# A change to a kernel

A Trainium2 kernel in Tile. Each change is traced through the code before it is run; then its result is given, and at the end why.

## The inputs

From the reference program:

~~~python
D_MODEL = 1024
BATCH = 1
SEQ = 2048
DEPTH = 2
GRID_W = 64
CTX_LEN = 256
D_CHUNK = D_MODEL // 4
D_ATTN = D_MODEL // 2
D_LRU = D_MODEL // 4
D_MIX = D_CHUNK + D_ATTN + D_LRU
CHUNK = 128
A_GROUPS = 4
A_GDIM = D_CHUNK // A_GROUPS
HEAD_DIM = 64
N_HEADS = D_ATTN // HEAD_DIM
N_KV_HEADS = N_HEADS // 4
GQA_GROUP = N_HEADS // N_KV_HEADS
D_KV = N_KV_HEADS * HEAD_DIM
Q_BLOCK = 128
ROPE_THETA = 10000.0
LRU_BLOCKS = 4
LRU_BDIM = D_LRU // LRU_BLOCKS
CONV_W = 4
LRU_C = 8.0
N_DIR = 2
IN_SPLITS = (D_CHUNK, D_CHUNK, D_CHUNK,
             D_ATTN, D_KV, D_KV, D_ATTN,
             D_LRU, D_LRU)
IN_OFFSETS = tuple(int(s) for s in np.cumsum(IN_SPLITS)[:-1])
D_IN = int(sum(IN_SPLITS))
ALPHA = (2.0 * DEPTH) ** 0.25
BETA = (8.0 * DEPTH) ** -0.25
LN_EPS = 1e-6
RMS_EPS = 1e-6
kernel_name = "hybrid_parallel_groups_dit_block"
_first_inputs = setup_inputs
_narrow_inputs = setup_inputs
~~~

The reference program's inputs, by name, type and shape:

~~~text
x: float32 [1, 2048, 1024]
c: float32 [1, 1024]
ctx: float32 [1, 256, 1024]
c_ctx: float32 [1024]
w_ada: float32 [2, 1024, 3072]
b_ada: float32 [2, 3072]
w_in: float32 [2, 1024, 2560]
a_norm_g: float32 [2, 256]
a_norm_b: float32 [2, 256]
a_ws: float32 [2, 4, 128, 128]
a_bs: float32 [2, 4, 128]
q_norm_g: float32 [2, 64]
k_norm_g: float32 [2, 64]
conv_w: float32 [2, 4, 256]
conv_b: float32 [2, 256]
lru_wr: float32 [2, 2, 4, 64, 64]
lru_br: float32 [2, 2, 256]
lru_wi: float32 [2, 2, 4, 64, 64]
lru_bi: float32 [2, 2, 256]
lru_lam: float32 [2, 2, 256]
w_o: float32 [2, 1024, 1024]
ln_g: float32 [2, 1024]
ln_b: float32 [2, 1024]
~~~

## The kernel

This version passes the check below. Parts that the changes do not touch are left out, as marked.

~~~python
import math
from contextlib import ExitStack
from types import SimpleNamespace
import concourse.bass as bass
import concourse.tile as tile
from concourse import mybir
from concourse._compat import with_exitstack
F32 = mybir.dt.float32
F16 = mybir.dt.float16
BF16 = mybir.dt.bfloat16
I32 = mybir.dt.int32
AF = mybir.ActivationFunctionType
OP = mybir.AluOpType
AX = mybir.AxisListType.X
PSUM = bass.MemoryType.PSUM
DRAM = bass.MemoryType.DRAM
D = 1024
KC = 8
SEQ = 2048
CTX = 256
TB = 256
NB = 1 + SEQ // TB
NKT = (CTX + SEQ) // 128
D_IN = 2560
ALPHA = (2.0 * 2) ** 0.25
LN_EPS = 1e-6
RMS_EPS = 1e-6
WS = 256.0
def rows_bcast(src, n, parts=128):
    return bass.AP(tensor=src.tensor, offset=src.offset, ap=[[0, parts], [1, n]])
class Router:
    def __init__(self, open_pool, groups):
        self.by = {}
        for i, tags in enumerate(groups):
            pool = open_pool(i)
            for t in tags.split():
                self.by[t] = pool
    def tile(self, shape, dtype, name, tag=None, bufs=None):
        kw = {} if bufs is None else {"bufs": bufs}
        return self.by[tag or name].tile(shape, dtype, name=name, tag=tag or name, **kw)
# ... lines 41 to 46 left out
):
    nc = tc.nc
    DEPTH = w_in.shape[0]
    V, S, G, T = nc.vector, nc.scalar, nc.gpsimd, nc.tensor
    cst = ctx.enter_context(tc.tile_pool(name="cst", bufs=1))
    dr = ctx.enter_context(tc.tile_pool(name="dr", bufs=1, space=DRAM))
    idF = cst.tile([128, 128], F32, name="idF")
    idH = cst.tile([128, 128], F16, name="idH")
    nhalf = cst.tile([128, 32], F32, name="nhalf")
    vcs = cst.tile([128, KC, 2], F32, name="vcs")
    adaT = [[cst.tile([128, KC, 2], F32, name=f"adaT{l}{j}") for j in range(2)] for l in range(DEPTH)]
    gate_d = [dr.tile([2, D], F32, name=f"gate_d{l}") for l in range(DEPTH)]
    x1_d = dr.tile([SEQ, D], F32, name="x1_d")
    c1_d = dr.tile([CTX, D], F32, name="c1_d")
    KK = cst.tile([128, 2, NKT, 128], F16, name="KK")
    KB = cst.tile([65, 2, NKT, 128], F16, name="KB")
    VX = cst.tile([128, NKT, 2, 130], F16, name="VX")
    MZ = [cst.tile([128, 2, 65], F16, name=f"MZ{i}") for i in range(3)]
    def rsq(pool, dst, src, scale, eps, n):
        t = pool.tile([128, n], F32, name="rsq_t", tag=f"rsq{n}", bufs=2)
        G.tensor_scalar(t, src, scale, eps, op0=OP.mult, op1=OP.add)
        G.tensor_tensor(dst, t, nhalf[:, :n], op=OP.pow)
    def consts_late():
        V.memset(nhalf, -0.5)
        V.tensor_copy(idH, idF)
        V.memset(VX[:, :, :, 128:129], 1.0)
        for m in MZ:
            V.memset(m, 0.0)
        G.memset(KB[64:65], 1.0)
    def ada_start():
        with tc.tile_pool(name="c0", bufs=1) as p, tc.tile_pool(name="c0p", bufs=1, space=PSUM) as pp:
            craw = p.tile([16, 128], F32, name="craw")
# ... lines 79 to 81 left out
            for j in range(2):
                for k in range(KC):
                    w = p.tile([128, 2, 512], F32, name=f"wada{j}{k}")
# ... lines 85 to 88 left out
            for j in range(2):
                bt = p.tile([2, D], F32, name=f"bt{j}")
                nc.scalar.dma_start(bt, rows_bcast(b_ada[0, j * D:(j + 1) * D], D, 2))
                bts.append(bt)
            iot = p.tile([128, 128], I32, name="iot")
# ... lines 94 to 96 left out
            cps = pp.tile([128, 2, KC], F32, name="cps")
            T.transpose(cps.rearrange("p i k -> p (i k)"), craw, idF[:16, :16])
            V.tensor_copy(vcs, cps.rearrange("p i k -> p k i"))
            for j in range(2):
                acc = pp.tile([2, 2, 512], F32, name=f"acc{j}")
# ... lines 102 to 104 left out
                row = p.tile([2, D], F32, name=f"row{j}")
                V.scalar_tensor_tensor(row, acc.rearrange("p a b -> p (a b)"), float(j), bts[j],
                                       op0=OP.add, op1=OP.add)
                tp = pp.tile([128, KC, 2], F32, name=f"tp{j}")
# ... lines 109 to 111 left out
    GRP = {"uv": (0, 512), "ag": (512, 512), "kv": (1024, 512), "bg": (1536, 512), "cc": (2048, 512)}
    def load_w(l, g, pool, stage):
        c0, w = GRP[g]
        wh = pool.tile([128, KC, w], F16, name=f"wh_{g}")
        wl = pool.tile([128, KC, w], F16, name=f"wl_{g}")
# ... lines 117 to 126 left out
    def open_ahead(l):
        def op(i):
            return wst.enter_context(tc.tile_pool(name=f"pre{l}_{i}", bufs=1, side="right", reuse_waits="tile"))
        pre[l] = Router(op, ["wh_cc wl_cc", "xhp xlp",
                             "gqk gsw ang anb lwh lwl wsh wsl pc sp t0 t1 t2 t3"][:3])
    def setup(l, stile, ptile, q):
# ... lines 133 to 140 left out
        gqk = K.gqk = pool.tile([128, 2, 64], F32, "gqk")
        q.dma_start(gqk[:, 0], rows_bcast(q_norm_g[l], 64))
        q.dma_start(gqk[:, 1], rows_bcast(k_norm_g[l], 64))
        K.ang = pool.tile([128, 256], F32, "ang")
        q.dma_start(K.ang, rows_bcast(a_norm_g[l], 256))
        K.anb = pool.tile([128, 256], F32, "anb")
# ... lines 147 to 153 left out
        pc = K.pc = pool.tile([128, 26], F32, "pc")
# ... lines 155 to 158 left out
        gsw = K.gsw = pool.tile([128, 2, 2, 2, 16], F32, "gsw")
# ... lines 160 to 163 left out
        sp = K.sp = pool.tile([128, 4], F32, "sp")
        t0, t1, t2, t3 = (pool.tile([128, 4], F32, f"t{i}") for i in range(4))
        S.activation(t0, pc[:, 0:4], AF.Abs)
        S.activation(t0, t0, AF.Exp, scale=-1.0)
        yield
        V.tensor_scalar(t1, t0, 2.0, None, op0=OP.add)
        V.reciprocal(t1, t1)
        V.tensor_tensor(t1, t1, t0, op=OP.mult)
        V.tensor_tensor(t2, t1, t1, op=OP.mult)
# ... lines 173 to 178 left out
        V.tensor_tensor(t3, t3, t1, op=OP.mult)
        V.tensor_scalar(t3, t3, 2.0, None, op0=OP.mult)
        V.tensor_scalar(t0, pc[:, 0:4], -1.0, 0.0, op0=OP.mult, op1=OP.max)
        V.tensor_tensor(t3, t3, t0, op=OP.add)
        V.tensor_scalar(sp, t3, 8.0, None, op0=OP.mult)
# ... lines 184 to 186 left out
        wsh = K.wsh = pool.tile([128, 4, 128], F16, "wsh")
        V.tensor_copy(wsh.rearrange("p g q -> p (g q)"), wsp)
        wsl = K.wsl = pool.tile([128, 4, 128], F16, "wsl")
        V.tensor_tensor(wsl.rearrange("p g q -> p (g q)"), wsp, wsh.rearrange("p g q -> p (g q)"),
                        op=OP.subtract)
        lwh = K.lwh = pool.tile([128, 2, 2, 2, 128], F16, "lwh")
        lwl = K.lwl = pool.tile([128, 2, 2, 2, 128], F16, "lwl")
# ... lines 194 to 206 left out
    def pump(gens, n):
        while n and gens:
            try:
                next(gens[0])
                n -= 1
            except StopIteration:
                gens.pop(0)
    def layer(l):
# ... lines 215 to 218 left out
        QSd = [dr.tile([128, 8, TB], F16, name=f"QSd{l}_{b}") for b in range(NB)]
        SBd = [dr.tile([128, 2, 512], F32, name=f"SBd{l}_{b}") for b in range(NB)]
        YAd = [dr.tile([128, 2, 2, TB], F16, name=f"YAd{l}_{b}") for b in range(NB)]
        YCd = [dr.tile([128, 2, 2, TB], F16, name=f"YCd{l}_{b}") for b in range(NB)]
        LRd = [dr.tile([4, 128, 2, TB], F32, name=f"LRd{l}_{b}") for b in range(NB)]
        full = lambda b: b > 0 or not last
        ysc = lambda b: 2.0 ** -4 if b else 2.0 ** -8
        lp = lctx.enter_context(tc.tile_pool(name=f"lp{l}", bufs=1))
        hbl = [None, None]
        hbc = lp.tile([128, 2], F32, name="hbc")
        def z_phase():
            st = ExitStack()
            def op(i):
                return st.enter_context(tc.tile_pool(name=f"z{l}_{i}", bufs=1, reuse_waits="tile"))
            def pop(i):
                return st.enter_context(tc.tile_pool(name=f"zps{l}_{i}", bufs=1, space=PSUM, reuse_waits="tile"))
# ... lines 235 to 238 left out
            K = SET[l]
# ... lines 240 to 242 left out
            def stage():
                t = stg[cnt[0] % len(stg)]
                cnt[0] += 1
                return zp.tile([128, 512], F32, name="wf", tag=t, bufs=dep.get(t, 1))
            order = ["cc", "ag", "kv", "uv", "bg"]
            def ada_gate():
                for h in range(2):
                    ps = pp.tile([2, 512], F32, name="gtp", tag="zps", bufs=4)
                    c0 = 2 * D + h * 512
                    for k in range(KC):
                        w = zp.tile([128, 512], F32, name="wga", tag="xm", bufs=2)
# ... lines 254 to 256 left out
                    bt = zp.tile([2, 512], F32, name="gbt", tag="sbg")
# ... lines 258 to 260 left out
            W = Wt[l]
            rxb = [None] * NB
            hfl = [None, None]
            def lru(b):
                n = TB
                rx = rxb[b]
                xr = zp.tile([128, 2, n], F32, name="xr", tag="xr")
# ... lines 268 to 274 left out
                xrh = zp.tile([128, 2, n], F16, name="xrh", tag="xrh")
                V.tensor_copy(xrh, xr)
                xrl = zp.tile([128, 2, n], F16, name="xrl", tag="xrl")
# ... lines 278 to 280 left out
                for d in range(2):
                    gt = []
                    for gi in range(2):
                        ps = pp.tile([128, 2, n], F32, name="gps", tag="zc", bufs=2)
                        g = zp.tile([128, 2, n], F32, name=f"gt{gi}", tag=f"gt{gi}", bufs=1 + gi)
# ... lines 286 to 299 left out
                    th = zp.tile([128, 2, n], F32, name="th", tag="th")
                    S.activation(th, r, AF.Tanh)
                    a = zp.tile([128, 2, n], F32, name="lra", tag="lra", bufs=2)
# ... lines 303 to 309 left out
                    if d == 0:
                        h = r
                        hc = zp.tile([128, 2], F32, name="hc", tag="hc", bufs=2)
# ... lines 313 to 332 left out
            IW = 1.0 / WS
            xT = {}
            side, sets, late = [], [], []
            def start(g):
                if next(g, 0) is None:
                    side.append(g)
            def tick():
                for g in list(side):
                    if next(g, 0) == 0:
                        side.remove(g)
            def prep(b):
                ci = 0 if b else 1
                src = x_src[(b - 1) * TB:b * TB] if b else c_src
                xh = zp.tile([128, KC, n], F16, name="xh", tag="xh", bufs=2)
                xl = zp.tile([128, KC, n], F16, name="xl", tag="xl", bufs=2)
                xn = {}
                def xload(h):
                    for t in range(2):
                        xt = zp.tile([128, 512], F32, name="xn", tag="xn", bufs=3)
                        nc.sync.dma_start(xt, src[t * 128:(t + 1) * 128, h * 512:(h + 1) * 512])
                        xn[t, h] = xt
# ... lines 354 to 356 left out
                for k2 in range(KC // 2):
# ... lines 358 to 360 left out
                    tr = pp.tile([128, 2, n], F32, name="tr", tag="tr", bufs=2)
                    xm = zp.tile([128, 2, n], F32, name="xm", tag="xm", bufs=2)
# ... lines 363 to 374 left out
            def nat(xT_b, t, g, c0=0):
                xh, xl = xT_b
                wh, wl = W[g]
                w = 512 - c0
                ps = pp.tile([128, 512], F32, name="zps", tag="zps", bufs=4)
                ts = slice(t * 128, (t + 1) * 128)
                for k in range(KC):
                    T.matmul(ps[:, :w], xh[:, k, ts], wh[:, k, c0:], start=(k == 0), stop=False)
                    T.matmul(ps[:, :w], xh[:, k, ts], wl[:, k, c0:], start=False, stop=False)
                    T.matmul(ps[:, :w], xl[:, k, ts], wh[:, k, c0:], start=False, stop=(k == KC - 1))
                return ps
            def gmlp(b, uv, sag):
                mv = zp.tile([128, 2, 2], F32, name="mv", tag="mv")
                for t in range(2):
                    s6 = zp.tile([128, 6], F32, name="s6", tag="s6", bufs=2)
                    V.bn_stats(s6, uv[:, t, 256:512])
                    V.bn_aggr(mv[:, t], s6)
                rv = zp.tile([128, 2], F32, name="rv", tag="rv")
# ... lines 393 to 399 left out
                vhl = zp.tile([128, 2, 2, 256], F16, name="vhl", tag="vhl")
# ... lines 401 to 406 left out
                ga = pp.tile([128, 4, 2, 64], F32, name="ga", tag="zps", bufs=4)
# ... lines 408 to 418 left out
                yt = pp.tile([128, 2, n], F32, name="yt", tag="tr", bufs=2)
# ... lines 420 to 422 left out
                ya = zp.tile([128, 2, 2, n], F16, name="ya", tag="vhl")
# ... lines 424 to 426 left out
            def heads(b, qk, ss):
                h0 = 0 if full(b) else 8
                nh = 10 - h0
                rs = zp.tile([128, 2, 10], F32, name="rs", tag="rs")
                rt = zp.tile([128, 2, 10], F32, name="rt", tag="rt")
# ... lines 432 to 434 left out
                if full(b):
                    QS = zp.tile([128, 8, n], F16, name="QS", tag="QS")
                kcs, qcs = [], []
                for t in range(2):
# ... lines 439 to 441 left out
                    t1 = zp.tile([128, 10, 64], F32, name="t1", tag="t1")
# ... lines 443 to 446 left out
                    else:
                        rp = zp.tile([128, 2, 64], F32, name="rp", tag="rp")
                        r0 = (b - 1) * TB + t * 128
                        nc.sync.dma_start(rp, rope[r0:r0 + 128])
                        ct = zp.tile([128, 2, 64], F32, name="ct", tag="ct")
                        G.tensor_tensor(ct, rp[:, 0:1].to_broadcast([128, 2, 64]), K.gqk, op=OP.mult)
                        sn = zp.tile([128, 2, 64], F32, name="sn", tag="sn")
                        G.tensor_tensor(sn, rp[:, 1:2].to_broadcast([128, 2, 64]),
                                        K.gsw.rearrange("p a h s f -> p a (h s f)"), op=OP.mult)
                        t2 = zp.tile([128, 10, 64], F32, name="t2", tag="t2")
# ... lines 457 to 467 left out
                    kc = zp.tile([128, 2, 3, 64], F16, name="kc", tag="kc", bufs=2)
# ... lines 469 to 471 left out
                    if full(b):
                        qc = zp.tile([128, 8, 2, 64], F16, name="qc", tag="qc", bufs=2)
# ... lines 474 to 478 left out
                for t in range(2):
# ... lines 480 to 483 left out
                    kp = pp.tile([128, 2, 2, 128], F16, name="kp", tag="tr", bufs=2)
# ... lines 485 to 489 left out
                    if full(b):
                        qp = pp.tile([128, 8, 128], F16, name="qp", tag="tr", bufs=2)
# ... lines 492 to 496 left out
            def block(b, bi):
# ... lines 498 to 500 left out
                rx = zp.tile([128, 2, n + 3], F32, name="rx", tag="rx", bufs=2)
                rxb[b] = rx
                sg = zp.tile([128, 2, n], F32, name="sg", tag="sbg")
                wh, wl = W["cc"]
                for cc in range(4 if full(b) else 2):
                    ps = pp.tile([128, n], F32, name="cps", tag="zc", bufs=2)
# ... lines 507 to 532 left out
                qk = [zp.tile([128, 10, 64], F32, name=f"qk{t}", tag="qk", bufs=2) for t in range(2)]
                ss = zp.tile([128, 2, 10], F32, name="ss", tag="ss")
                if full(b):
                    sag = zp.tile([128, 2, 256], F32, name="sag", tag="sag", bufs=2)
# ... lines 537 to 544 left out
                for t in range(2):
                    kt = 2 * b + t
                    c0 = 0 if full(b) else 256
                    ps = nat(xTb, t, "kv", c0)
                    o = 256 - c0
                    S.copy(qk[t][:, (4 if full(b) else 8):10].rearrange("p a b -> p (a b)"), ps[:, 0:o + 128])
                    pv = ps[:, o + 128:o + 256].rearrange("p (a b) -> p a b", b=64)
                    S.activation(VX[:, kt, :, 64:128], pv, AF.Copy, scale=IW)
                    V.scalar_tensor_tensor(VX[:, kt, :, 0:64], pv, IW, VX[:, kt, :, 64:128],
                                           op0=OP.mult, op1=OP.subtract)
                    sq = zp.tile([128, 10, 64], F32, name="sq", tag="t1")
                    S.activation(sq[:, h0:], qk[t][:, h0:], AF.Square)
                    V.tensor_reduce(ss[:, t, h0:], sq[:, h0:], axis=AX, op=OP.add)
                    tick()
                start(heads(b, qk, ss))
                if full(b):
                    uv = zp.tile([128, 2, 512], F32, name="uv", tag="uv")
                    for t in range(2):
                        ps = nat(xTb, t, "uv")
                        S.activation(uv[:, t], ps, AF.Gelu_apprx_tanh, scale=IW)
                        tick()
                    start(gmlp(b, uv, sag))
                    pump(late, 100)
                    for t in range(2):
                        sbg = zp.tile([128, 512], F32, name="sbg", tag="sbg")
                        ps = nat(xTb, t, "bg")
                        S.activation(sbg, ps, AF.Silu, scale=IW)
                        nc.sync.dma_start(SBd[b][:, t], sbg)
                        tick()
            border = list(range(NB)) if full(0) else [1, 0] + list(range(2, NB))
            with tc.manual_schedule(engines={nc.tensor.engine}):
                if border[0] in xpre:
                    xT[border[0]] = xpre.pop(border[0])
                else:
                    pump([prep(border[0])], 100)
                if l == 0:
                    pump([load_w(l, "cc", pre[l], stage)], 100)
                    sets.append(setup(l, lambda sh, dt, nm: zp.tile(sh, dt, nm, tag="xm", bufs=2),
                                      lambda sh, dt, nm: pp.tile(sh, dt, nm, tag="tr", bufs=2), nc.scalar))
# ... lines 584 to 589 left out
                else:
                    start(late[0])
                for bi, b in enumerate(border):
                    if l == 0 and bi == 1:
                        start(ada_gate())
                    block(b, bi)
                    while bi + 1 < NB and border[bi + 1] not in xT:
                        tick()
                while side:
                    tick()
            st.close()
        def att_phase():
            st = ExitStack()
            def op(i):
                return st.enter_context(tc.tile_pool(name=f"a{l}_{i}", bufs=1, reuse_waits="tile"))
            def pop(i):
                return st.enter_context(tc.tile_pool(name=f"aps{l}_{i}", bufs=1, space=PSUM, reuse_waits="tile"))
            p = Router(op, ["aQS aQB", "P Pl", "asb wad brow pxn pxm pm ol rc", "yB yt aya ayc", "OH OL",
                            "gB lng lnb r xw st6 amv arv anm rsq1"])
            pp = Router(pop, ["stp", "pv", "sps", "mm"])
            OH = p.tile([128, KC, D], F16, name="OH")
            OL = p.tile([128, KC, D], F16, name="OL")
            gB = p.tile([128, 2, D], F32, name="gB")
            lng = p.tile([128, D], F32, name="lng")
            lnb = p.tile([128, D], F32, name="lnb")
            PE, DV, PO = range(3)
            vt = [0.0, 0.0, 0.0]
            def use(e, cost):
                vt[e] = max(vt[e], vt[PE]) + cost
            def less_busy(cv, cg):
                v = max(vt[DV], vt[PE]) + cv <= max(vt[PO], vt[PE]) + cg
                use(DV if v else PO, cv if v else cg)
                return V if v else G
            def lru_back(p):
                items = [(b, cc) for b in ([0] if full(0) else []) + list(range(NB - 1, 0, -1)) for cc in range(2)]
                lrs = {}
                def ld(b, cc):
                    lr = lrs[b, cc] = p.tile([128, 4, TB], F32, name="lr", tag="lr", bufs=2)
                    na = 4 if b else 3
                    nc.sync.dma_start(lr[:, 0:na], LRd[b][0:na, :, cc].rearrange("a p t -> p a t"))
                ld(*items[0])
                for i, (b, cc) in enumerate(items):
                    if i + 1 < len(items):
                        ld(*items[i + 1])
                    yield
                    lr = lrs.pop((b, cc))
                    if b == 0:
                        hb = lr[:, 2]
                    else:
                        hb = p.tile([128, TB], F32, name="hb", tag=f"hb{cc}", bufs=2)
                        V.tensor_tensor_scan(hb[:, ::-1], lr[:, 2, ::-1], lr[:, 3, ::-1], hbl[cc],
                                             op0=OP.mult, op1=OP.add)
                        hbl[cc] = hb[:, 0:1]
                        use(DV, 0.35)
                    yield
                    G.tensor_tensor(lr[:, 0], lr[:, 0], hb, op=OP.add)
                    G.tensor_tensor(lr[:, 0], lr[:, 0], lr[:, 1], op=OP.mult)
                    use(PO, 1.4)
                    yield
                    yc = p.tile([128, 2, TB], F16, name="yc", tag="yc", bufs=2)
                    S.activation(yc[:, 0], lr[:, 0], AF.Copy, scale=ysc(b))
                    yield
                    V.scalar_tensor_tensor(yc[:, 1], lr[:, 0], ysc(b), yc[:, 0], op0=OP.mult, op1=OP.subtract)
                    use(DV, 0.33)
                    nc.sync.dma_start(YCd[b][:, :, cc], yc)
            def wo_prep():
                wfs = {}
                def ld(k):
                    wfs[k] = p.tile([128, D], F32, name="wof", tag="xw", bufs=2)
                    nc.sync.dma_start(wfs[k], w_o[l, k * 128:(k + 1) * 128])
                ld(0)
                ld(1)
                nc.sync.dma_start(gB[:, 0], rows_bcast(gate_d[l][0], D))
                if full(0):
                    nc.sync.dma_start(gB[:, 1], rows_bcast(gate_d[l][1], D))
                nc.sync.dma_start(lng, rows_bcast(ln_g[l], D))
                nc.sync.dma_start(lnb, rows_bcast(ln_b[l], D))
                for _ in range(3):
                    yield
                for k in range(KC):
                    S.activation(OH[:, k], wfs[k], AF.Copy, scale=WS)
                    yield
                    for q in range(2):
                        qs = slice(q * 512, (q + 1) * 512)
                        V.scalar_tensor_tensor(OL[:, k, qs], wfs[k][:, qs], WS, OH[:, k, qs],
                                               op0=OP.mult, op1=OP.subtract)
                        use(DV, 0.6)
                        yield
                    if k + 2 < KC:
                        ld(k + 2)
                G.tensor_scalar(gB[:, 0], gB[:, 0], 2.0 ** -4, 1.0, op0=OP.mult, op1=OP.mult)
                use(PO, 1.0)
            units = [(b, h) for b in range(1, NB) for h in range(8)]
            if full(0):
                first = [(0, h) for h in range(8)]
                m = len(units) - 8
                units = (units[:m + 4] + first[0:3] + units[m + 4:m + 5] + first[3:6] + units[m + 5:m + 6]
                         + first[6:8] + units[m + 6:])
            blk, sbs, yas = {}, {}, {}
            def load(b):
                QS = p.tile([128, 8, TB], F16, name="aQS", tag="aQS", bufs=2)
                nc.sync.dma_start(QS, QSd[b])
                QB = p.tile([65, 8, TB], F16, name="aQB", tag="aQB", bufs=2)
                nc.sync.dma_start(QB[0:64], QSd[b][0:64])
                blk[b] = (QS, QB)
            def load_sb(b):
                sb = p.tile([128, 2, 512], F32, name="asb", tag="asb", bufs=2)
                nc.sync.dma_start(sb, SBd[b])
                sbs[b] = sb
            def load_ya(b):
                ya = p.tile([128, 2, 2, TB], F16, name="aya", tag="aya", bufs=2)
                nc.sync.dma_start(ya, YAd[b])
                yc = p.tile([128, 2, 2, TB], F16, name="ayc", tag="ayc", bufs=2)
                nc.sync.dma_start(yc, YCd[b])
                yas[b] = (ya, yc)
            def maxp(u):
                b, h = units[u]
                if h == 0:
                    load(b)
                QS, QB = blk[b]
                kv = h // 4
                nk = CTX + SEQ if b else CTX
                mz = MZ[u % 3]
                for t in range(2):
                    pm = p.tile([128, 5], F32, name="pm", tag="pm", bufs=4)
                    i = 0
                    for k0 in range(0, nk, 512):
                        w = min(512, nk - k0)
                        ps = pp.tile([128, 512], F32, name="sps", tag="sps", bufs=3)
                        T.matmul(ps[:, :w], QS[:, h, t * 128:(t + 1) * 128],
                                 KK[:, kv].rearrange("p a b -> p (a b)")[:, k0:k0 + w], start=True, stop=True)
                        V.tensor_reduce(pm[:, i:i + 1], ps[:, :w], axis=AX, op=OP.max)
                        use(PE, w / 2370)
                        use(DV, 0.06 + w / 960)
                        i += 1
                        if i < 5 or t == 0:
                            yield
                    V.tensor_reduce(mz[:, t, 64:65], pm[:, :i], axis=AX, op=OP.max, negate=True)
                    use(DV, 0.08)
                for _ in range(5):
                    yield
                mp = pp.tile([65, TB], F32, name="mp", tag="sps", bufs=3)
                for t in range(2):
                    T.matmul(mp[:, t * 128:(t + 1) * 128], mz[:, t], idH, start=True, stop=True)
                S.copy(QB[64:65, h], mp[64:65])
            def ada_pe(l2):
                for j in (1, 0, 2):
                    for h in range(2):
                        c0 = j * D + h * 512
                        acc = pp.tile([2, 512], F32, name="acc", tag="mm", bufs=1)
                        brow = p.tile([128, 512], F32, name="brow", tag="brow")[0:2]
                        nc.sync.dma_start(brow, rows_bcast(b_ada[l2, c0:c0 + 512], 512, 2))
                        ws = {}
                        def ld(k):
                            ws[k] = p.tile([128, 512], F32, name="wad", tag="wad", bufs=3)
                            nc.sync.dma_start(ws[k], w_ada[l2, k * 128:(k + 1) * 128, c0:c0 + 512])
                        for k in range(3):
                            ld(k)
                        yield
                        yield
                        for k in range(KC):
                            T.matmul(acc, vcs[:, k], ws[k], start=(k == 0), stop=(k == KC - 1))
                            use(PE, 0.86)
                            if k + 3 < KC:
                                ld(k + 3)
                            yield
                        V.scalar_tensor_tensor(brow, acc, float(j == 1), brow, op0=OP.add, op1=OP.add)
                        use(DV, 0.6)
                        if j == 2:
                            nc.sync.dma_start(gate_d[l2][:, h * 512:(h + 1) * 512], brow)
                            yield
                            continue
                        yield
                        yield
                        tp = pp.tile([128, 4, 2], F32, name="atp", tag="sps", bufs=3)
                        for k in range(4):
                            T.transpose(tp[:, k], brow[:, k * 128:(k + 1) * 128], idF[:2, :2])
                        V.tensor_copy(adaT[l2][j][:, 4 * h:4 * h + 4], tp)
            def prep_ahead(l2, b, pool):
                xh = pool.tile([128, KC, TB], F16, name="xhp")
                xl = pool.tile([128, KC, TB], F16, name="xlp")
                for t in range(2):
                    ts = slice(t * 128, (t + 1) * 128)
                    xt = p.tile([128, D], F32, name="pxn", tag="pxn")
                    r0 = (b - 1) * TB + t * 128
                    nc.sync.dma_start(xt, x1_d[r0:r0 + 128])
                    for _ in range(4):
                        yield
                    for q in range(2):
                        tr = pp.tile([128, 4, 128], F32, name="ptr", tag="sps", bufs=3)
                        xm = p.tile([128, 4, 128], F32, name="pxm", tag="pxm")
# ... lines 781 to 783 left out
                        for i in range(4):
                            k = 4 * q + i
                            S.activation(xm[:, i], tr[:, i], AF.Identity, bias=adaT[l2][0][:, k, 0:1],
                                         scale=adaT[l2][1][:, k, 0:1])
                        yield
                        ks = slice(4 * q, 4 * q + 4)
                        G.tensor_scalar(xh[:, ks, ts], xm, 1.0, 1.0, op0=OP.mult, op1=OP.mult)
                        use(PO, 0.5)
                        yield
                        V.tensor_tensor(xl[:, ks, ts], xm, xh[:, ks, ts], op=OP.subtract)
                        use(DV, 0.6)
                        yield
                xpre[b] = (xh, xl)
            def load_w_ahead(l2, g, pool):
                c0, w = GRP[g]
                wh = pool.tile([128, KC, w], F16, name=f"wh_{g}")
                wl = pool.tile([128, KC, w], F16, name=f"wl_{g}")
                Wt[l2][g] = (wh, wl)
                ws = {}
                def ld(k):
                    ws[k] = p.tile([128, 512], F32, name="wfp", tag="wad", bufs=3)
                    nc.sync.dma_start(ws[k], w_in[l2, k * 128:(k + 1) * 128, c0:c0 + w])
                ld(0)
                ld(1)
                for k in range(KC):
# ... lines 809 to 811 left out
                    yield
                    S.activation(wh[:, k], ws[k], AF.Copy, scale=WS)
                    yield
                    V.scalar_tensor_tensor(wl[:, k], ws[k], WS, wh[:, k], op0=OP.mult, op1=OP.subtract)
                    use(DV, 0.6)
            yBs, pvs, pls, exps = {}, {}, {}, []
            wos, lnq, outs, done = [], [], [], set()
            tail = [0]
            def scores(u, j):
                b, h = units[u]
                QS, QB = blk[b]
                kv = h // 4
                if j == 0 and h == 0:
                    load_sb(b)
                if j == 0 and h == 7:
                    load_ya(b)
                ps = pp.tile([128, 2, TB], F32, name="stp", tag="stp", bufs=2)
                for i in range(2):
                    kt = 2 * j + i
                    T.matmul(ps[:, i], KK[:, kv, kt], QS[:, h], start=True, stop=False)
                    T.matmul(ps[:, i], KB[:, kv, kt], QB[:, h], start=False, stop=True)
                use(PE, 0.44)
                P = p.tile([128, 2, TB], F32, name="P", tag="P", bufs=PB)
                S.activation(P, ps, AF.Exp)
                exps.append((u, j, P))
            def low():
                u, j, P = exps.pop(0)
                Ph = P.bitcast(BF16).rearrange("p i (t c) -> p i t c", c=2)[:, :, :, 1]
                Pl = p.tile([128, 2, TB], F16, name="Pl", tag="Pl", bufs=PB - 1)
                less_busy(0.6, 1.23).tensor_tensor(Pl, P, Ph, op=OP.subtract)
                pls[u, j] = (Ph, Pl)
            def attend(u, j):
                b, h = units[u]
                kv = h // 4
                npr = NKT // 2 if b else 1
                if j == 0:
                    pvs[u] = pp.tile([128, 2, 130], F32, name="pv", tag="pv", bufs=2)
                pv = pvs[u]
                Ph, Pl = pls.pop((u, j))
                for i in range(2):
                    kt = 2 * j + i
                    for t in range(2):
                        ts = slice(t * 128, (t + 1) * 128)
                        first = j == 0 and i == 0 and t == 0
                        end = j == npr - 1 and i == 1 and t == 1
                        T.matmul(pv[:, t, 0:129], Ph[:, i, ts], VX[:, kt, kv, 0:129], start=first,
                                 stop=False, skip_group_check=True)
                        T.matmul(pv[:, t, 64:129], Pl[:, i, ts], VX[:, kt, kv, 64:129], start=False,
                                 stop=end, skip_group_check=True)
                use(PE, 0.35)
                if j == npr - 1:
                    outs.append(head_out(u))
            def head_out(u):
                b, h = units[u]
                pv = pvs.pop(u)
                ol = p.tile([128, 2, 64], F32, name="ol", tag="ol", bufs=2)
                S.copy(ol, pv[:, :, 0:64])
                yield
                sb = sbs[b]
                if h == 0:
                    yBs[b] = p.tile([128, 2, 512], F32, name="yB", tag="yB", bufs=2)
                yB = yBs[b]
                rc = p.tile([128, 2], F32, name="rc", tag="rc", bufs=2)
                V.reciprocal(rc, pv[:, :, 128])
                V.tensor_tensor(ol, ol, pv[:, :, 64:128], op=OP.add)
                for t in range(2):
                    hs = slice(h * 64, (h + 1) * 64)
                    V.scalar_tensor_tensor(yB[:, t, hs], ol[:, t], rc[:, t:t + 1], sb[:, t, hs],
                                           op0=OP.mult, op1=OP.mult)
                use(DV, 0.7)
                if h == 7:
                    wos.append(wo(b))
            def wo(b):
                yB = yBs.pop(b)
                blk.pop(b)
                sbs.pop(b)
                ya, yc = yas.pop(b)
                ci = 0 if b else 1
                src = x_src[(b - 1) * TB:b * TB] if b else c_src
                dst = x_dst[(b - 1) * TB:b * TB] if b else c1_d
                yt = p.tile([128, 2, 4, TB], F16, name="yt", tag="yt", bufs=1)
                def ptile(shape, name):
                    if not tail[0]:
                        return pp.tile(shape, F32, name=name, tag="mm", bufs=1)
                    tail[0] += 1
                    return pp.tile(shape, F32, name=name, tag="sps", bufs=3)
                xts = []
                for t in range(2):
                    xt = p.tile([128, D], F32, name="xt", tag="xw", bufs=2)
# ... lines 901 to 904 left out
                for c2 in range(2):
                    ps = ptile([128, 2, TB], "ytp")
                    for i in range(2):
                        for t in range(2):
                            cc = 2 * c2 + i
                            T.transpose(ps[:, i, t * 128:(t + 1) * 128], yB[:, t, cc * 128:(cc + 1) * 128], idF)
                    use(PE, 0.44)
                    cs = slice(2 * c2, 2 * c2 + 2)
                    S.activation(yt[:, 0, cs], ps, AF.Copy, scale=ysc(b))
                    yield
                    V.scalar_tensor_tensor(yt[:, 1, cs], ps, ysc(b), yt[:, 0, cs], op0=OP.mult, op1=OP.subtract)
                    use(DV, 0.6)
                    yield
                    yield
                def chunk(hl, k, ts):
                    if k < 2:
                        return ya[:, hl, k, ts]
                    if k < 6:
                        return yt[:, hl, k - 2, ts]
                    return yc[:, hl, k - 6, ts]
                for t in range(2):
                    ts = slice(t * 128, (t + 1) * 128)
                    xt = xts[t]
                    r = p.tile([128, D], F32, name="r", tag="r", bufs=2)
                    st6 = p.tile([128, 2, 6], F32, name="st6", tag="st6", bufs=2)
                    for nh in range(2):
                        ns = slice(nh * 512, (nh + 1) * 512)
                        ps = ptile([128, 512], "wops")
                        for k in (0, 1, 6, 7, 2, 3, 4, 5):
                            T.matmul(ps, chunk(0, k, ts), OH[:, k, ns], start=(k == 0), stop=False)
                            T.matmul(ps, chunk(0, k, ts), OL[:, k, ns], start=False, stop=False)
                            T.matmul(ps, chunk(1, k, ts), OH[:, k, ns], start=False, stop=(k == 5))
                            use(PE, 0.65)
                            yield
                        V.tensor_tensor(r[:, ns], ps, gB[:, ci, ns], op=OP.mult)
                        V.scalar_tensor_tensor(r[:, ns], xt[:, ns], ALPHA, r[:, ns], op0=OP.mult, op1=OP.add)
                        use(DV, 1.2)
                        yield
                        V.bn_stats(st6[:, nh], r[:, ns])
                        use(DV, 0.6)
                        yield
                    lnq.append(affine(b, t, r, st6, dst[ts]))
            def affine(b, t, r, st6, dst):
                mv = p.tile([128, 2], F32, name="amv", tag="amv", bufs=2)
                V.bn_aggr(mv, st6)
                use(DV, 0.1)
                yield
                rv = p.tile([128, 1], F32, name="arv", tag="arv", bufs=2)
                rsq(p, rv, mv[:, 1:2], 1.0, LN_EPS, 1)
                use(PO, 0.7)
                yield
                yield
                nm = p.tile([128, 1], F32, name="anm", tag="anm", bufs=2)
                V.tensor_scalar(nm, mv[:, 0:1], rv, -1.0, op0=OP.mult, op1=OP.mult)
                use(DV, 0.13)
                yield
                for q in range(4):
                    qs = slice(q * 256, (q + 1) * 256)
                    S.activation(r[:, qs], r[:, qs], AF.Identity, bias=nm, scale=rv)
                    yield
                    e = less_busy(0.4, 0.79)
                    e.tensor_tensor(r[:, qs], r[:, qs], lng[:, qs], op=OP.mult)
                    yield
                    e = less_busy(0.4, 0.79)
                    e.tensor_tensor(r[:, qs], r[:, qs], lnb[:, qs], op=OP.add)
                    yield
                nc.sync.dma_start(dst, r)
                if t:
                    done.add(b)
            LAG = 3
            PB = 5
            steps = [(u, j) for u, (b, h) in enumerate(units) for j in range(NKT // 2 if b else 1)]
            mx = [maxp(u) for u in range(len(units))]
            def upto(u):
                while len(units) - len(mx) <= u and mx:
                    try:
                        next(mx[0])
                    except StopIteration:
                        mx.pop(0)
            class Rate:
                def __init__(self, rate):
                    self.rate, self.due = rate, 0.0
                def __call__(self, gens):
                    self.due += self.rate
                    n = int(self.due)
                    self.due -= n
                    pump(gens, n)
            begin, need = {}, {}
            for s, (u, j) in enumerate(steps):
                begin.setdefault(u, s)
            total = 0
            for u, (b, h) in enumerate(units):
                total += 14 if b else 7
                need[u] = total + 1
            pumped, due = need[1], 0.0
            def pace(s):
                nonlocal pumped, due
                u0 = steps[s][0]
                rate = 0.0
                for u in range(u0 + 1, min(u0 + 5, len(units))):
                    rate = max(rate, (need[u] - pumped) / max(begin[u] - 2 - s, 1))
                due += rate
                n = int(due)
                due -= n
                pumped += n
                pump(mx, n)
            rights = ExitStack()
            lrp = rights.enter_context(tc.tile_pool(name=f"lr{l}", bufs=1, side="right", reuse_waits="tile"))
            def ahead():
                rights.close()
                if last:
                    return
                while adas or 1 not in done:
                    yield
                open_ahead(l + 1)
                for g in (prep_ahead(l + 1, 1, pre[l + 1]), load_w_ahead(l + 1, "cc", pre[l + 1]),
                          setup(l + 1, lambda sh, dt, nm: p.tile(sh, dt, nm, tag="wad", bufs=3),
                                lambda sh, dt, nm: pp.tile(sh, dt, nm, tag="sps", bufs=3), nc.sync)):
                    for a in g:
                        yield
            backs, preps, later = [lru_back(lrp)], [wo_prep()], [ahead()]
            adas = [] if last else [ada_pe(l + 1)]
            rwo, rln, rback, rprep, rlater = (Rate(x) for x in (0.8, 0.5, 1.6, 0.6, 0.6))
            with tc.manual_schedule(engines={nc.tensor.engine, nc.vector.engine, nc.scalar.engine,
                                             nc.gpsimd.engine}):
                upto(1)
                for s in range(len(steps) + LAG):
                    if s < len(steps):
                        u, j = steps[s]
                        if j == 0:
                            upto(u)
                        scores(u, j)
                        pace(s)
                    for g in list(outs):
                        pump([g], 1)
                    outs[:] = [g for g in outs if g.gi_frame is not None]
                    if len(exps) > 1 or s >= len(steps):
                        if exps:
                            low()
                    if s >= LAG:
                        attend(*steps[s - LAG])
                    rwo(wos)
                    rln(lnq)
                    if adas:
                        pump(adas, 1)
                        if s == 70:
                            pump(adas, 1000)
                    rback(backs)
                    rprep(preps)
                    if s == 60:
                        pump(backs, 1000)
                        pump(preps, 1000)
                    if s > 60:
                        rlater(later)
                pump(outs, 100)
                pump(later, 10000)
                tail[0] = 1
                while wos or lnq:
                    pump(wos, 1)
                    pump(lnq, 1)
            st.close()
        z_phase()
# ... lines 1067 to 1069 left out
    SET = [SimpleNamespace() for _ in range(DEPTH)]
# ... lines 1071 to 1078 left out
_INS = ['x', 'c', 'ctx', 'c_ctx', 'w_ada', 'b_ada', 'w_in', 'a_norm_g', 'a_norm_b', 'a_ws', 'a_bs',
        'q_norm_g', 'k_norm_g', 'conv_w', 'conv_b', 'lru_wr', 'lru_br', 'lru_wi', 'lru_bi', 'lru_lam',
        'w_o', 'ln_g', 'ln_b']
_OUTS = [((1, 2048, 1024), 'float32')]
def rope_table(n=SEQ, grid_w=64, theta=10000.0, nf=16):
    import numpy as np
    pos = np.arange(n)
    inv = np.power(np.float32(theta), -np.arange(nf, dtype=np.float32) / np.float32(nf)).astype(np.float32)
    tab = np.zeros((n, 2, 2, 2, nf), np.float32)
    for half, idx in enumerate((pos // grid_w, pos % grid_w)):
        ang = idx.astype(np.float32)[:, None] * inv
        co, si = np.cos(ang), np.sin(ang)
        tab[:, 0, half, 0], tab[:, 0, half, 1] = co, co
        tab[:, 1, half, 0], tab[:, 1, half, 1] = -si, si
    return tab.reshape(n, 2, 64)
def kernel(**inputs):
# ... lines 1095 to 1101 left out
    for name in _INS + ["rope"]:
        a = rope_table() if name == "rope" else _np.ascontiguousarray(inputs[name])
        arrays[f"in_{name}_dram"] = a
        args.append(nc.dram_tensor(f"in_{name}_dram", a.shape, _mybir.dt.from_np(a.dtype), kind="ExternalInput").ap())
    for i, (shape, dtype) in enumerate(_OUTS):
        dt = _mybir.dt.from_np(_np.dtype(dtype))
        args.append(nc.dram_tensor(f"out_{i}_dram", shape, dt, kind="ExternalOutput").ap())
# ... lines 1109 to 1113 left out
~~~

## The check

Each version is built for the chip and then run in the instruction-level simulator with its race detector on. The run must end, and the outputs must be finite and agree with the reference within bounds. A version can fail by a data race, a semaphore race, a deadlock, NaN or inf, wrong values, a read of memory that it has not written, or a refusal by the build. The simulator fills memory that was never written with NaN and refuses most reads of bytes that still belong to an earlier tile. Tile gives a tile its slot at its first write; tiles of one tag take their slots in the order in which the code first writes them, while other ready work may be reordered; a deadlock over slots is found when the kernel is built. The race detector takes semaphore waits and drains, with what follows from them, as order. Queue order serves between TensorE's matmuls and transposes, except in the row-tile case below; on another engine it does not order a compute instruction's write after an earlier compute instruction's read, whatever the distance. It also counts as data races, when nothing orders them, two engines on one PSUM bank and 32-partition quadrant, reads included; two matmuls from different row tiles of one tiling mode into one bank and quadrant; and two Pool instructions in which different Q7 cores both read or both write the same 16 partitions, the cores being counted from each operand's start partition. A wait on an engine's compute instruction covers its earlier compute instructions. Most reads of SBUF or PSUM bytes last written under another tensor's name are refused, padding included.

## Change 1, to the kernel above

~~~diff
--- before.py
+++ after.py
@@ -624,34 +624,43 @@
                 items = [(b, cc) for b in ([0] if full(0) else []) + list(range(NB - 1, 0, -1)) for cc in range(2)]
                 lrs = {}
                 def ld(b, cc):
-                    lr = lrs[b, cc] = p.tile([128, 4, TB], F32, name="lr", tag="lr", bufs=2)
+                    lr = lrs[b, cc] = p.tile([128, 4, TB], F32, name="lr", tag="lr", bufs=3)
                     na = 4 if b else 3
                     nc.sync.dma_start(lr[:, 0:na], LRd[b][0:na, :, cc].rearrange("a p t -> p a t"))
                 ld(*items[0])
-                for i, (b, cc) in enumerate(items):
-                    if i + 1 < len(items):
+                n, hbs, ycs = len(items), {}, {}
+                for i in range(n + 3):
+                    if i + 1 < n:
                         ld(*items[i + 1])
-                    yield
-                    lr = lrs.pop((b, cc))
-                    if b == 0:
-                        hb = lr[:, 2]
-                    else:
-                        hb = p.tile([128, TB], F32, name="hb", tag=f"hb{cc}", bufs=2)
-                        V.tensor_tensor_scan(hb[:, ::-1], lr[:, 2, ::-1], lr[:, 3, ::-1], hbl[cc],
-                                             op0=OP.mult, op1=OP.add)
-                        hbl[cc] = hb[:, 0:1]
-                        use(DV, 0.35)
-                    yield
-                    G.tensor_tensor(lr[:, 0], lr[:, 0], hb, op=OP.add)
-                    G.tensor_tensor(lr[:, 0], lr[:, 0], lr[:, 1], op=OP.mult)
-                    use(PO, 1.4)
-                    yield
-                    yc = p.tile([128, 2, TB], F16, name="yc", tag="yc", bufs=2)
-                    S.activation(yc[:, 0], lr[:, 0], AF.Copy, scale=ysc(b))
-                    yield
-                    V.scalar_tensor_tensor(yc[:, 1], lr[:, 0], ysc(b), yc[:, 0], op0=OP.mult, op1=OP.subtract)
-                    use(DV, 0.33)
-                    nc.sync.dma_start(YCd[b][:, :, cc], yc)
+                    if 0 <= i - 3:
+                        b, cc = items[i - 3]
+                        hb, yc = hbs.pop((b, cc)), ycs.pop((b, cc))
+                        V.scalar_tensor_tensor(yc[:, 1], hb, ysc(b), yc[:, 0], op0=OP.mult, op1=OP.subtract)
+                        use(DV, 0.33)
+                        nc.sync.dma_start(YCd[b][:, :, cc], yc)
+                    if 0 <= i - 2 < n:
+                        b, cc = items[i - 2]
+                        yc = ycs[b, cc] = p.tile([128, 2, TB], F16, name="yc", tag="yc", bufs=2)
+                        S.activation(yc[:, 0], hbs[b, cc], AF.Copy, scale=ysc(b))
+                    if 0 <= i - 1 < n:
+                        b, cc = items[i - 1]
+                        lr, hb = lrs.pop((b, cc)), hbs[b, cc]
+                        G.tensor_tensor(hb, lr[:, 0], hb if b else lr[:, 2], op=OP.add)
+                        G.tensor_tensor(hb, hb, lr[:, 1], op=OP.mult)
+                        use(PO, 1.4)
+                    if i < n:
+                        b, cc = items[i]
+                        lr = lrs[b, cc]
+                        hb = hbs[b, cc] = p.tile([128, TB], F32, name="hb", tag="hb", bufs=4)
+                        if b:
+                            V.tensor_tensor_scan(hb[:, ::-1], lr[:, 2, ::-1], lr[:, 3, ::-1], hbl[cc],
+                                                 op0=OP.mult, op1=OP.add)
+                            if b > 1:
+                                hc = p.tile([128, 1], F32, name="hbk", tag=f"hbk{cc}", bufs=2)
+                                V.tensor_copy(hc, hb[:, 0:1])
+                                hbl[cc] = hc
+                            use(DV, 0.4)
+                    yield
             def wo_prep():
                 wfs = {}
                 def ld(k):
@@ -681,10 +690,7 @@
                 use(PO, 1.0)
             units = [(b, h) for b in range(1, NB) for h in range(8)]
             if full(0):
-                first = [(0, h) for h in range(8)]
-                m = len(units) - 8
-                units = (units[:m + 4] + first[0:3] + units[m + 4:m + 5] + first[3:6] + units[m + 5:m + 6]
-                         + first[6:8] + units[m + 6:])
+                units = [(0, h) for h in range(8)] + units
             blk, sbs, yas = {}, {}, {}
             def load(b):
                 QS = p.tile([128, 8, TB], F16, name="aQS", tag="aQS", bufs=2)
@@ -823,7 +829,7 @@
                 kv = h // 4
                 if j == 0 and h == 0:
                     load_sb(b)
-                if j == 0 and h == 7:
+                if j == (6 if b else 0) and h == 7:
                     load_ya(b)
                 ps = pp.tile([128, 2, TB], F32, name="stp", tag="stp", bufs=2)
                 for i in range(2):
@@ -925,6 +931,8 @@
                 for t in range(2):
                     ts = slice(t * 128, (t + 1) * 128)
                     xt = xts[t]
+                    while len(lnq) > 1:
+                        yield
                     r = p.tile([128, D], F32, name="r", tag="r", bufs=2)
                     st6 = p.tile([128, 2, 6], F32, name="st6", tag="st6", bufs=2)
                     for nh in range(2):
@@ -972,6 +980,7 @@
                 if t:
                     done.add(b)
             LAG = 3
+            s0 = 8 if full(0) else 0
             PB = 5
             steps = [(u, j) for u, (b, h) in enumerate(units) for j in range(NKT // 2 if b else 1)]
             mx = [maxp(u) for u in range(len(units))]
@@ -996,7 +1005,7 @@
             for u, (b, h) in enumerate(units):
                 total += 14 if b else 7
                 need[u] = total + 1
-            pumped, due = need[1], 0.0
+            pumped, due = need[0], 0.0
             def pace(s):
                 nonlocal pumped, due
                 u0 = steps[s][0]
@@ -1024,10 +1033,10 @@
                         yield
             backs, preps, later = [lru_back(lrp)], [wo_prep()], [ahead()]
             adas = [] if last else [ada_pe(l + 1)]
-            rwo, rln, rback, rprep, rlater = (Rate(x) for x in (0.8, 0.5, 1.6, 0.6, 0.6))
+            rwo, rln, rback, rprep, rlater = (Rate(x) for x in (0.8, 0.5, 0.33, 0.45, 0.6))
             with tc.manual_schedule(engines={nc.tensor.engine, nc.vector.engine, nc.scalar.engine,
                                              nc.gpsimd.engine}):
-                upto(1)
+                upto(0)
                 for s in range(len(steps) + LAG):
                     if s < len(steps):
                         u, j = steps[s]
@@ -1043,18 +1052,23 @@
                             low()
                     if s >= LAG:
                         attend(*steps[s - LAG])
-                    rwo(wos)
+                    if not preps and not adas:
+                        rwo(wos)
+                        if len(wos) > 1:
+                            rwo(wos)
                     rln(lnq)
+                    if len(lnq) > 1:
+                        rln(lnq)
                     if adas:
                         pump(adas, 1)
-                        if s == 70:
+                        if s == 70 + s0:
                             pump(adas, 1000)
                     rback(backs)
                     rprep(preps)
-                    if s == 60:
+                    if s == 66 + s0:
                         pump(backs, 1000)
                         pump(preps, 1000)
-                    if s > 60:
+                    if s > 66 + s0:
                         rlater(later)
                 pump(outs, 100)
                 pump(later, 10000)
~~~

### Trace

1. Hunks in order.
- `lru_back`: `lr` bufs 2 to 3. The loop becomes a four-stage pipeline over `i in range(n + 3)` with one `yield` per trip. One tag `hb` (bufs 4) replaces `hb0`/`hb1`, carries `hbk0`/`hbk1` (bufs 2) are new, and `yc` stays at bufs 2.
- `units`: the eight units of block 0 move from near the end to the front.
- `scores`: `load_ya` at h == 7 moves to j == 6 for b > 0 and stays at j == 0 for b == 0.
- `wo`: waits while `len(lnq) > 1` before taking `r` and `st6`.
- `s0 = 8 if full(0) else 0`; `pumped = need[0]`; `upto(0)`.
- Rates: `rback` 1.6 to 0.33, `rprep` 0.6 to 0.45. `rwo` is gated on `not preps and not adas`. The forced flushes move to `s == 70 + s0` and `s == 66 + s0`, and `rlater` starts after the latter.

2. `lr` slots. Item k is loaded in trip k-1 (item 0 before the loop), scanned in trip k, and last read by `G.tensor_tensor(hb, hb, lr[:, 1], op=OP.mult)` in trip k+1. Item k+3 is loaded in trip k+2. Live after the load in trip 5: items 4, 5, 6, so three slots are enough. In the last trips `i + 1 < n` is false and nothing is loaded.

3. `hb` slots. Item k is written by the scan in trip k (b > 0) or by the first G op in trip k+1 (b == 0), and last read by `V.scalar_tensor_tensor(yc[:, 1], hb, ...)` in trip k+3. Is the first-write order upset by b == 0? Trip 1 writes hb of item 0, trip 2 writes hb of item 1 and then scans item 2. The order stays 0, 1, 2. Item 4 is written in trip 4, after item 0's last read in trip 3. For b == 0 the G op reads `lr[:, 2]`, not the unwritten `hb`, and `lr[:, 3]` is never touched.

4. The carry. G now overwrites `hb` in place, so the next scan cannot read `hb[:, 0:1]`. `V.tensor_copy(hc, hb[:, 0:1])` is traced before the G ops, and Tile orders both the read of the scan's result and G's later write. Block 8 starts from the `hbl` that the left-out z-phase lines set, as before; block 7 reads the copy from block 8. With two `hbk` slots per cc, the older one has been read by its scan before the third copy. Block 1 makes no copy and needs none.

5. `yc`. Item k is taken in trip k+2 and sent by DMA in trip k+3; item k+2 is taken in trip k+4. Two slots hold. G touches only SBUF in the new ops. `lrp` is a plain pool, so the new tags need no Router entry. It grows from about 14 KiB to 18 KiB, on the right side that later holds `cc` weights (16 KiB), `xhp`/`xlp` (8 KiB) and the setup tiles, which together are larger. That space question closes on these sizes.

6. The moved units. For layer 0 the steps are s = 0..7 for (0,0)..(0,7), one step each, because `range(NKT // 2 if b else 1)` gives one j. Block 1 then takes s = 8..79. `pv` has two slots: `attend` of unit u runs at s = u+3, and its `head_out` is pumped at s = u+4 and u+5, each before that step's `attend`. Unit u+2 takes the slot at s = u+5, after those reads.

7. Who writes YCd[b] before `load_ya(b)` reads it? The read is `nc.sync.dma_start(yc, YCd[b])`. The printed writer is `nc.sync.dma_start(YCd[b][:, :, cc], yc)` in `lru_back`. For b = 1, `load_ya(1)` runs at unit (1,7), j = 6: s = 8 + 63 + 6 = 77. The flush `pump(backs, 1000)` is at s = 74, so block 1 is written first. Later blocks come later still. Layer 1 has s0 = 0: flush at 66, read at 69.

8. For b = 0 in layer 0, `load_ya(0)` runs inside `scores(7, 0)` at s = 7. Items 0 and 1 are (0,0) and (0,1). Their DMAs come in trips i = 3 and i = 4, that is the fourth and fifth `next`. `rback` accumulates 0.33 per step: after s = 3 it has pumped 1, after s = 6 the sum is 2.31 and it has pumped 2. Only trips 0 and 1 have run, so not even the Scalar copy of item 0 is traced. The fifth `next` needs 0.33·m ≥ 5, so m = 16 and s = 15.

9. Does anything else advance `backs` before s = 7? `upto(0)` and `pace` pump `mx` only; `rprep` pumps `preps`; the flush is at s = 74. `rback(backs)` also comes after `scores` in the same trip. So the DMA out of `YCd[0]` is traced eight steps before the write of its cc = 1 half, and before that of cc = 0 too (fourth `next`, m = 13, s = 12). Tile derives dependences from the code's order, so it sees a reader of bytes without a writer. No reordering supplies the data: the later write becomes a write after that read. Before the change, block 0's h = 7 unit stood near the end, long after the flush at s = 60.

10. Other places. `wo(0)` waits for `preps` and `adas`, gone by about s = 78. `yB` of block 2 is first needed at about s = 93, by which time the transposes of `yB(0)` are traced. `load_sb(2)` at s = 80 follows the final read of `sb(0)`. The `len(lnq) > 1` wait drains because `rln(lnq)` and the tail loop keep pumping `lnq`. `rights.close()` runs only once `rlater` starts, at s > 74, after the flush. The left-out parts of `scores` and `head_out` do not bear on these counts.

11. Weighing. The pipeline's slots and carry stand up. Certain on every schedule is the read of `YCd0_0` at s = 7 with its writes traced at s = 12 and s = 15. It should be met as a read of never-written DRAM, either refused when the tile has no written bytes or read as NaN and seen on as such through `chunk(…)` for block 0. The forecast is a read of unwritten memory, with NaN or a build refusal as the less likely names for the same fault.

Verdict before the run: it reads memory that it has not written, or goes out of bounds (chance of passing: 4 in 100).

### Result

The version produced NaN or inf.

~~~text
NonfiniteError: YCd0_0_236 has 131072 nan elements, 100%
~~~

## Trying a fix

Steps 8 and 9 found it: `YCd0_0` is layer 0, block 0, and 131072 = 128·2·2·256 is its whole tile, hence 100%. The repair must trace `load_ya(0)` after s = 15 but before `wo(0)` pops `yas`; unit (1,4), at s = 44, does both.

~~~diff
--- before.py
+++ after.py
@@ -830,6 +830,8 @@
                 if j == 0 and h == 0:
                     load_sb(b)
-                if j == (6 if b else 0) and h == 7:
+                if j == 6 and h == 7:
                     load_ya(b)
+                if full(0) and b == 1 and h == 4 and j == 0:
+                    load_ya(0)
                 ps = pp.tile([128, 2, TB], F32, name="stp", tag="stp", bufs=2)
                 for i in range(2):
~~~

At s = 44 `rback` has made 14 calls, so both halves of `YCd[0]` are traced and the load waits for them. `ada_pe` needs 71 calls, so `wo(0)` cannot start before s = 71. The `aya` and `ayc` slots are still taken in the order 0, 1, 2, the third at s = 149, after `wo(0)`. A later fault hidden by the early stop remains the risk, since nothing past this read was simulated; the printed counts speak for a pass. Chance of passing: 85 in 100.

The patched version passed the check.

The pass confirms that `load_ya(0)` at s = 44 comes after both stores and before `wo(0)` takes the tile; it was not run on a chip. This cures the fault, giving up only the early load; unit (1,4) rests on the 0.33 rate. That `wo(0)` is done with its tiles before s = 149 rests in part on lines 901 to 904, which are left out. "nothing past this read was simulated" is more than the message shows: it names one NaN tile, not what other engines had run. `load_ya(1)` in layer 1 needs no mending: flush s = 66, load s = 69.

## Why change 1 failed

The rule comes from Tile's tracking of accesses in the order in which the code issues them: a load traced before its store has no writer to wait for, and the later store waits for the load instead. Before the change, block 0's place near the end of `units` protected the load. A chip (not run) would be harmed: block 0 would use whatever DRAM held.

The trace in hindsight. Steps 8 and 9 decided it, and both recount correctly. Step 11 chose the wrong form of report: it ranked "NaN or a build refusal as the less likely names", while the run reported NaN. Step 10's "gone by about s = 78" holds with room to spare: by the printed yields `adas` runs out at s = 70 and `preps` at s = 62. Step 10 also speaks of left-out parts of `scores` and `head_out`, but both are printed whole; the left-out lines nearby are in `load_w_ahead` and `wo`. Step 4 took the initial `hbl` from left-out lines. The patched version keeps the new pipeline, its slots and its carry, so those doubts are settled for the simulator.

To carry over. When units are reordered, or a background generator's rate or the place of a load is changed, recount for each tile that one part of the code writes and another reads the step at which its store is traced and the step at which its load is traced, starting with the loads that move earlier and the stores that move later.
